# A change to a kernel

A Trainium2 kernel in raw Bass. Each change is traced through the code before it is run; then its result is given, and at the end why.

## The inputs

From the reference program:

~~~python
D_MODEL = 1024
BATCH = 1
SEQ = 1024
DEPTH = 1
DEC_BATCH = 8
DEC_SEQ = 1
PAST_LEN = 2048
PAGE_SIZE = 128
N_HEADS = 8
HEAD_DIM = 64
N_KV_HEADS = 2
GROUP = N_HEADS // N_KV_HEADS
ROT_DIM = HEAD_DIM // 4
ROPE_THETA = 500000.0
CMP_BLOCK = 32
CMP_STRIDE = 16
CMP_HIDDEN = 64
SEL_BLOCK = 64
N_SEL = 16
SEL_FORCE = 1.0e6
WINDOW = 512
Q_BLOCK = 128
D_RNN = D_MODEL
RNN_BLOCKS = 8
RNN_BW = D_RNN // RNN_BLOCKS
CONV_W = 4
RG_C = 8.0
N_EXPERTS = 64
TOP_K = 6
D_EXPERT = 256
D_SHARED = 256
ROUTED_SCALE = 2.5
MOE_BLOCK = 128
DN_ALPHA = (2.0 * DEPTH) ** 0.25
DN_BETA = (8.0 * DEPTH) ** -0.25
LN_EPS = 1e-5
Q_WIDTH = N_HEADS * HEAD_DIM
KV_WIDTH = 2 * N_KV_HEADS * HEAD_DIM
IN_SPLITS = (Q_WIDTH, KV_WIDTH, KV_WIDTH, KV_WIDTH, 3 * N_HEADS, D_RNN, D_RNN, D_MODEL, D_MODEL)
N_IN = sum(IN_SPLITS)
F32 = jnp.float32
kernel_name = 'hybrid_nsa_rglru_moe_deepnorm_step'
~~~

The reference program's inputs, by name, type and shape:

~~~text
x_prompt: float32 [1, 1024, 1024]
x_sample: float32 [8, 1, 1024]
cache_cmp_kv: float32 [1, 160, 128, 2, 2, 64]
cache_sel_kv: float32 [1, 160, 128, 2, 2, 64]
cache_win_kv: float32 [1, 8, 512, 2, 2, 64]
state_conv: float32 [1, 8, 3, 1024]
state_rnn: float32 [1, 8, 1024]
page_table: int32 [8, 16]
w_in: float32 [1, 1024, 5400]
conv_w: float32 [1, 4, 1024]
conv_b: float32 [1, 1024]
w_rg_a: float32 [1, 8, 128, 128]
b_rg_a: float32 [1, 1024]
w_rg_i: float32 [1, 8, 128, 128]
b_rg_i: float32 [1, 1024]
lru_lambda: float32 [1, 1024]
cmp_pos_k: float32 [1, 32, 64]
cmp_pos_v: float32 [1, 32, 64]
w_cmp_k1: float32 [1, 32, 64, 64]
w_cmp_k2: float32 [1, 64, 64]
w_cmp_v1: float32 [1, 32, 64, 64]
w_cmp_v2: float32 [1, 64, 64]
w_branch_attn: float32 [1, 512, 1024]
w_branch_rnn: float32 [1, 1024, 1024]
w_out: float32 [1, 1024, 1024]
ln1_g: float32 [1, 1024]
ln1_b: float32 [1, 1024]
w_router: float32 [1, 1024, 64]
router_bias: float32 [1, 64]
w_exp_gate: float32 [1, 64, 1024, 256]
w_exp_up: float32 [1, 64, 1024, 256]
w_exp_down: float32 [1, 64, 256, 1024]
w_sh_gate: float32 [1, 1024, 256]
w_sh_up: float32 [1, 1024, 256]
w_sh_down: float32 [1, 256, 1024]
ln2_g: float32 [1, 1024]
ln2_b: float32 [1, 1024]
~~~

## The kernel

This version passes the check below. Parts that the changes do not touch are left out, as marked.

~~~python
from contextlib import ExitStack
import numpy as np
import concourse.bass as bass
from concourse import mybir
F32 = mybir.dt.float32
I32 = mybir.dt.int32
U32 = mybir.dt.uint32
ALU = mybir.AluOpType
ACT = mybir.ActivationFunctionType
AX = mybir.AxisListType.X
P = 128
D = 1024
KT = D // P
# ... lines 14 to 101 left out
def attention_plan():
    units, per, qk, rel = [], {}, 0, 0
    G, lo = 0, 0
    for i in range(7, -1, -1):
        units.append(dict(i=i, kind="c", n=2, group=None, after=None))
        for j in range(4):
# ... lines 108 to 112 left out
            for p, (kind, c, t0, n) in enumerate(parts):
# ... lines 114 to 145 left out
def build(nc, a, o, x1_dram, y_dram):
    ctx = ExitStack()
    with ctx:
        arena = ctx.enter_context(nc.sbuf_tensor("arena", [P, 52736], F32))
# ... lines 150 to 276 left out
        s124 = [[at(20480, 4, P), at(20992, 4, P), at(21504, 4, P)], [at(22016, 4, P), at(41104, 4, P), at(41616, 4, P)]]
        OPERAND = {"wb": (RT, 4, [at(42400 + 2064 * m, 4, HT) for m in range(3)]),
                   "wa": (AT, 2, [at(48592 + 1032 * m, 2, HT) for m in range(3)]),
                   "in": (xT, 4, [at(12256, 4, HT), at(14320, 4, HT), at(50592, 4, HT)])}
        assert E0 + 8256 + 2 * NTOK == 41104
        def quarter(x, h, j):
            return x[:, h * HT + j * QT:h * HT + (j + 1) * QT]
        def quarters(x, j):
            return x.rearrange("p (t j c) -> p t j c", t=2, j=2)[:, :, j, :]
        x1T = at(4000, KT, NTOK)
        x1tok = at(12256, NT, D)
        xr = at(21472, 2, D)
        lnw = at(25568, 4, D)
        st = at(29664, 2, 16)
        wout = at(42400, KT, D)
        assert E0 == 30784 and E0 + 8256 + 3 * NTOK <= 42400
        wrt = at(29760, KT, NE)
        wsg = at(39040, KT, DE)
        wsu = at(50592, KT, DE)
        wsd = at(48192, 2, D)
        shT = at(21472, 2, NTOK)
        sil = at(41088, NTOK)
        HA = 23536
        sc = at(HA, NT, NE)
        Mm = at(HA + 576, NT, NE)
        idxf = at(HA + 1152, NT, 8)
        rb = at(HA + 1224, NE)
        selv = at(HA + 1288, NE)
        sel8 = at(HA + 1352, 8)
        wk = at(HA + 1360, 8)
        oh = at(HA + 1368, TOPK, NE)
        tmp6 = at(30272, TOPK, NE)
        tabf = at(30272, 2, P)
        cnt = at(45120, NT, NE)
        cum = at(45696, NT + 1, NE)
        pos = at(46336, NT, NE)
        lift = at(46912, NT, NE)
        nbl, cs, base, step8, ebase = (at(50240 + NE * k, NE) for k in range(5))
        ridx = at(42120, NE)
        dstf = at(42184, TOPK)
        blkf = at(42192, NT, 2, 8)
        tabb = at(42340, 4)
        at_row = at(45120, 2, TOPK, P)
        at_blk = at(46656, 2, TOPK, P)
        assert HA + 1368 + 384 <= 25568
        wex = arena[:, 30784:38976].rearrange("p (h s k n) -> p h s k n", h=2, s=2, k=KT)
        wexd = at(38976, 2, 2, D)
        up_w = [wex[:, :, 0], wex[:, :, 1], at(4000, 2, KT * DE).rearrange("p h (k n) -> p h k n", k=KT), at(12256, 2, KT * DE).rearrange("p h (k n) -> p h k n", k=KT)]
        down_w = [wexd[:, 0], wexd[:, 1], at(8096, 2, D), at(16352, 2, D)]
        s_set = [sem(f"wset{w}") for w in range(4)]
        xg = at(43072, 2, D)
        xgT = at(45120, 2, KT, P)
        hsl = at(47168, 2, DE)
        hh_ = at(47680, 2, DE)
        hT = at(48192, 2, 2, P)
        ysb = at(48704, 2, D)
        ACC0 = 16
        ACC = [ACC0, ACC0 + NTOK]
        y_rows = y_dram.rearrange("b p d -> (b p) d")[0:ACC0 + 2 * NTOK, :]
        acc_rows = [y_rows[r0:r0 + NTOK, :] for r0 in ACC]
        other = at(30784, NT, D)
        wtab = y_dram.rearrange("b p d -> (b p d) ()")[0:NTOK * 8, :]
        assert NTOK * 8 <= ACC0 * D
        pgidx = isb("pgidx", [P, BD])
        i8 = isb("i8", [P, 8], U32)
        dsti = isb("dsti", [P, 2, TOPK])
        rowb = isb("rowb", [P, 2, 8])
        slotall = isb("slotall", [P, P])
        tokall = isb("tokall", [P, P])
        idxs = isb("idxs", [P, 2])
        dsts = isb("dsts", [P, 2])
        izero = isb("izero", [P, 3])
        pause = isb("pause", [P, 2])
        blke = isb("blke", [1, P])
        nblk = isb("nblk", [1, 4])
        widx = rowb[:, 0, 0:2]
        wrow = at(29700, 2)
# ... lines 354 to 360 stand in the diff
        s_wtb = sem("wtb_in")
        cmpc_mm = sem("cmpc_mm")
        cmpc_ev = sem("cmpc_ev")
        x_turned = sem("x_turned")
        xT_ready = sem("xT_ready")
        tok_mm = sem("tok_mm")
        tok_ev = sem("tok_ev")
        rope_done = sem("rope_done")
        tok_turned = sem("tok_turned")
        tokT_ready = sem("tokT_ready")
        out_done = sem("out_done")
        s_w1 = sem("w1_in")
        cmp_mm = sem("cmp_mm")
        cmp_ev = sem("cmp_ev")
        qk_done = sem("qk_done")
        mx_done = sem("mx_done")
        exp_done = sem("exp_done")
        coef_done = sem("coef_done")
        scale_done = sem("scale_done")
        pt_done = sem("pt_done")
        pt_ev = [sem("pt_ev0"), sem("pt_ev1")]
        pv_done = sem("pv_done")
        o_ev = sem("o_ev")
        rel_done = sem("rel_done")
        fall_done = sem("fall_done")
        for name in ("gu_mm", "gu_free", "xg", "xgT_mm", "xgT_ev", "yd", "ix", "pg"):
            sem(name + "0"), sem(name + "1")
        for name in ("y_mm", "y_ev", "y_ev2", "hT_mm", "hT_ev", "sl_done"):
            sem(name)
        block = ctx.enter_context(nc.Block())
        PC = 8
        CT_BANKS = (5, 0, 6)
        WIN_AT = {2: (0, 1, 2), 3: (3, 4, 5), 4: (6, 7)}
        ct_at = {}
        for b in range(BD):
            for u in range(8):
                ct_at["c", b, u] = len(ct_at)
                if u in (3, 5, 7) and (u - 3) // 2 < len(WIN_AT.get(b - 1, ())):
                    ct_at["w", WIN_AT[b - 1][(u - 3) // 2]] = len(ct_at)
            if b == 6:
                ct_at["s"], ct_at["p"] = len(ct_at), len(ct_at) + 1
        NCT = len(ct_at)
        CMP_OUT, CMP_S, GROUP, PC_T, CMP_PV = 1, 3, 7, 9, 11
        SEL_U = 4 * BD
        HALF = [slice(0, 32), slice(32, 64)]
        col = [32 * (b % 2) + 8 * (b // 2) for b in range(BD)]
        SEL_BC = [(2 * (m // 8) + m % 2, m % 8 // 2) for m in range(4 * BD)]
        def window_seq(b, u):
            w = WIN_AT.get(b - 1, ())
            return w[(u - 3) // 2] if u in (3, 5, 7) and (u - 3) // 2 < len(w) else None
        GP = [slice(0, 64), slice(64, 128)]
        def rows_of(t):
            return P if t < NT - 1 else BD
        TAIL = [NT - 1] + list(range(NT - 1))
        ORDER = [NT - 1, NT - 2] + list(range(NT - 2))
        CT_AT = {j: 2 * (j - 2) for j in range(2, 6)}
        before = {n: 2 * NT + 3 * (2 + n // 2) + n + (1 if n % 2 == 0 else 3) for n in range(8)}
        ct_bank = [6 + before[n] % 2 for n in range(8)]
        GATE, UP = (2, 3, 1), (4, 5, 0)
        stream = []
        for n in range(KT):
            stream += [("in", C_U + n * P), ("in", C_G + n * P)]
        stream += [("in", C_A), ("in", C_B)]
        stream += [("wb", n * P) for n in range(KT)] + [("wa", n * P) for n in range(KT)]
        for n in range(1, KT):
            stream += [("in", C_A + n * P), ("in", C_B + n * P)]
        RING = 4
        due, filled = [], [0] * RING
        for b, (kind, _) in enumerate(stream):
            filled[b % RING] += 32 if kind == "wa" else 16
            due.append(filled[b % RING])
        s_ring = [sem(f"ring{k}") for k in range(RING)]
        SEL_IN = [(sem("sg0"), 16), (sem("sg1"), 16), (sem("pg0"), 80), (sem("pg1"), 80), (sem("pg0"), 96), (sem("pg1"), 96), (sem("sg0"), 32), (sem("sg1"), 32)]
        w_used = sem("w_used")
        PAIRS = [(2 * KT + 2 + 2 * i, stream[2 * KT + 2 + 2 * i][0]) for i in range(2 * KT - 1)]
        PROD, PEV, ADD = 7, 3, 5
        st_mm = sem("st_mm")
# ... lines 438 to 447 left out
        def _(sp):
            def x_tile(t):
                n = rows_of(t)
                src = a["x_prompt"][t * P:(t + 1) * P, :] if n == P else a["x_sample"]
                sp.dma_start(xin[0:n, t % 4, :], src).then_inc(s_x[t % 4], 16)
            sp.dma_start(ident, a["consts"][:, 0:P]).then_inc(s_load[0], 16)
            x_tile(0)
            for h in range(2):
                sp.dma_start(wta[:, 4 * h:4 * h + 4, 0:KV], a["w_in"][512 * h:512 * h + 512, QW:QW + KV].rearrange("(k p) n -> p k n", p=P)).then_inc(s_wta, 16)
            sp.dma_start(wta[:, :, KV:KV + 24], a["w_in"][:, QW + 3 * KV:TOKW].rearrange("(k p) n -> p k n", p=P)).then_inc(s_wta, 16)
            for t in range(1, 4):
                x_tile(t)
            for k in range(KT):
                sp.dma_start(wtb[:, k, 0:QW], a["w_in"][k * P:(k + 1) * P, 0:QW]).then_inc(s_wtb, 16)
                sp.dma_start(wtb[:, k, QW:QW + 2 * KV], a["w_in"][k * P:(k + 1) * P, QW + KV:QW + 3 * KV]).then_inc(s_wtb, 16)
            for t in range(4, NT):
                sp.wait_ge(x_turned, 2 * (t - 3))
                x_tile(t)
            sp.dma_start(arena[:, P:NCONST], a["consts"][:, P:NCONST]).then_inc(s_const, 16)
            for r in range(8):
                sp.dma_start(pgidx[r::8, :], a["page_table"].rearrange("b j -> j b"), allow_slow_non_contiguous=True).then_inc(sem("ptab_in"), 16)
            sp.wait_ge(x_turned, 2 * NT)
            for kv in range(2):
                w1 = a["w1k" if kv == 0 else "w1v"].rearrange("(m p q) d f -> q m d p f", m=2, p=8, q=2)
                for q in range(2):
                    for m in range(2):
                        sp.dma_start(W1[GP[q], kv, :, m * 64:m * 64 + 64], w1[q, m]).then_inc(s_w1, 16)
                sp.dma_start(W2[0:64, kv, :], a["w2k" if kv == 0 else "w2v"]).then_inc(s_w1, 16)
                for g in range(2):
                    sp.dma_start(crow[64:66, :, kv * P + g * 64:kv * P + g * 64 + 64],
                                 a["posk" if kv == 0 else "posv"].rearrange("(m s) d -> m s d", m=2)).then_inc(s_w1, 16)
            sp.wait_ge(cmpc_ev, 8)
            sp.dma_start(o["cmp_p"].rearrange("(t p) c -> p t c", p=P), kvraw[:, 1:9, 0:KV]).then_inc(out_done, 16)
            sp.wait_ge(out_done, 16)
            sp.dma_start(crow[0:64, :, :].rearrange("p s c -> p (s c)"), o["cmp_p"].rearrange("(n s) c -> n (s c)", s=16)).then_inc(s_w1, 16)
            sp.dma_start(o["win_s"][:, 0:WINDOW - 1, :], a["win"][:, 1:WINDOW, :]).then_inc(out_done, 16)
            sp.dma_start(o["conv_s"][:, 0:2, :], a["state_conv"][:, 1:3, :]).then_inc(out_done, 16)
            sp.wait_ge(rope_done, NT)
            sp.dma_start(o["sel_p"].rearrange("(t p) c -> p t c", p=P), kvraw[:, 1:9, KV:2 * KV]).then_inc(out_done, 16)
            sp.dma_start(o["win_p"].rearrange("(t p) c -> p t c", p=P), kvraw[:, 5:9, 2 * KV:3 * KV]).then_inc(out_done, 16)
            sp.dma_start(o["cmp_s"], kvraw[0:BD, 0, 0:KV]).then_inc(out_done, 16)
            sp.dma_start(o["sel_s"], kvraw[0:BD, 0, KV:2 * KV]).then_inc(out_done, 16)
            sp.dma_start(o["win_s"][:, WINDOW - 1, :], kvraw[0:BD, 0, 2 * KV:3 * KV]).then_inc(out_done, 16)
            for m in met:
                sp.wait_ge(m, 1)
            sp.wait_ge(out_done, 8 * 16)
            for b in range(BD):
                sp.dma_start(wKV[:, b, :, :], a["win"][b].rearrange("(t p) c -> p t c", p=P)).then_inc(sem("win_in"), 16)
            sv = sem("win_in")
            sp.wait_ge(sem("dk2_used"), 16)
            for b in range(2):
                sp.dma_start(early[b], a["w_in"][:, stream[b][1]:stream[b][1] + P].rearrange("(k p) n -> p k n", p=P)).then_inc(s_ring[b], 16)
            sp.wait_ge(sem("dk2_used"), 24)
            sp.dma_start(wra, a["w_rg_a"].rearrange("n c d -> c n d")).then_inc(sv, 16)
            sp.dma_start(wri, a["w_rg_i"].rearrange("n c d -> c n d")).then_inc(sv, 16)
            sp.dma_start(vrows[0:24], a["state_conv"].rearrange("b r (k c) -> (b r) k c", c=P)).then_inc(sv, 16)
            sp.dma_start(vrows[24:32], a["state_rnn"].rearrange("b (k c) -> b k c", c=P)).then_inc(sv, 16)
            sp.dma_start(vrows[32:36], a["conv_w"].rearrange("r (k c) -> r k c", c=P)).then_inc(sv, 16)
            for k, nm in enumerate(("conv_b", "b_rg_a", "b_rg_i", "lru_lambda")):
                sp.dma_start(vrows[36 + k:37 + k], a[nm].rearrange("r (k c) -> r k c", c=P)).then_inc(sv, 16)
            sp.wait_ge(sem("dk2_used"), SEL_U + 1)
            for b, (kind, c0) in enumerate(stream):
                if b < 2:
                    continue
                if b >= RING:
                    held = (b - RING - PAIRS[0][0]) // 2
                    sp.wait_ge(*((st_mm, 2 * PROD * (held + 1)) if held >= 0 else (w_used, b - RING + 1)))
                s = b % RING
                if kind == "wa":
                    for g in range(2):
                        sp.dma_start(ring[GP[g], s, 0:4, :],
                                     a["w_branch_attn"].rearrange("(g j d) n -> g d j n", g=2, j=4)[g, :, :, c0:c0 + P]).then_inc(s_ring[s], 16)
                else:
                    w = a["w_in"] if kind == "in" else a["w_branch_rnn"]
                    sp.dma_start(ring[:, s, :, :], w[:, c0:c0 + P].rearrange("(k p) n -> p k n", p=P)).then_inc(s_ring[s], 16)
                if b == 2 * KT + RING - 1:
                    sp.wait_ge(sem("vec_ev"), 3)
                    wide = lambda x: x.rearrange("r (k c) -> r k c", c=P)
                    sp.dma_start(wide(o["conv_p"]), orows[0:3]).then_inc(out_done, 16)
# ... lines 527 to 536 stand in the diff
                t = TAIL[m]
                n = rows_of(t)
                src = a["x_prompt"][t * P:(t + 1) * P, :] if n == P else a["x_sample"]
                sp.dma_start(xr[0:n, m % 2, :], src).then_inc(s_xin[m % 2], 16)
            x_in(0)
            x_in(1)
            for k, nm in enumerate(("ln1_g", "ln1_b", "ln2_g", "ln2_b")):
                sp.dma_start(lnw[:, k, :], a[nm].broadcast_to([P, D])).then_inc(sem("wrt_in"), 16)
            sp.dma_start(wrt, a["w_router"].rearrange("(k p) n -> p k n", p=P)).then_inc(sem("wrt_in"), 16)
            sp.dma_start(rb, a["router_bias"].broadcast_to([P, NE])).then_inc(sem("wrt_in"), 16)
            sp.dma_start(wsg, a["w_sh_gate"].rearrange("(k p) n -> p k n", p=P)).then_inc(s_load[3], 16)
            sp.dma_start(wsu, a["w_sh_up"].rearrange("(k p) n -> p k n", p=P)).then_inc(s_load[3], 16)
            for m, t in enumerate(TAIL):
                n = rows_of(t)
                if m + 2 < NT:
                    sp.wait_ge(sem("xr_used"), m + 1)
                    x_in(m + 2)
                sp.wait_ge(sem("x1_done"), m + 1)
                sp.dma_start(x1_dram[t * P:t * P + n, :], x1tok[0:n, t, :]).then_inc(sem("x1_out"), 16)
            sp.wait_ge(sem("mix_mm"), NT)
            sp.dma_start(wsd, a["w_sh_down"].rearrange("(k p) n -> p k n", p=P)).then_inc(s_load[2], 16)
            def gate_up_in(w, x):
                for h, name in enumerate(("w_exp_gate", "w_exp_up")):
                    sp.dma_start(up_w[w][:, h].rearrange("p k n -> p (k n)"),
                                 a[name][bass.ds(x, 1), :, :].rearrange("u (p k) n -> (u p) (k n)", p=P)).then_inc(s_set[w], 16)
            def down_in(w, x):
                sp.dma_start(down_w[w].rearrange("p k n -> p (k n)"),
                             a["w_exp_down"][bass.ds(x, 1), :, :].rearrange("u (p k) n -> (u p) (k n)", p=P)).then_inc(s_set[w], 16)
            for w in range(2):
                gate_up_in(w, w)
            sp.wait_ge(sem("held"), 4)
            for t in range(NT):
                n = rows_of(t)
                sp.dma_start(acc_rows[1][t * P:t * P + n, :], xg[0:n, 0, :]).then_inc(sem("set_out"), 16)
            sp.wait_ge(sem("M_done"), NT)
            sp.dma_start(wtab[0:SEQ * 8, :].rearrange("(t p k) o -> p t (k o)", p=P, k=8), wfin[:, 0:NT - 1, :]).then_inc(sem("set_out"), 16)
            sp.dma_start(wtab[SEQ * 8:NTOK * 8, :].rearrange("(p k) o -> p (k o)", k=8), wfin[0:BD, NT - 1, :]).then_inc(sem("set_out"), 16)
            sp.wait_ge(sem("shT_done"), 2)
            down_in(0, 0)
            sp.wait_ge(sem("sh_mm"), 4)
            gate_up_in(2, 2)
            down_in(2, 2)
            sp.wait_ge(sem("table_step"), 4)
            down_in(1, 1)
            for t in range(NT):
                n = rows_of(t)
                sp.wait_ge(sem("acc_done"), t + 1)
                sp.dma_start(acc_rows[0][t * P:t * P + n, :], x1tok[0:n, t, :]).then_inc(sem("x1_out"), 16)
            blocks = sp.value_load(nblk[0:1, 0:1], min_val=NE, max_val=NBLK)
            landed = [sp.value_load(nblk[0:1, 1 + s:2 + s], min_val=8 * NE, max_val=8 * NBLK) for s in range(2)]
            sp.wait_ge(sem("x1_out"), 32 * NT)
            gate_up_in(3, 3)
            down_in(3, 3)
            def spare_in(q, w):
                x = sp.value_load(blke[0:1, bass.ds(q * 4 + w, 1)], min_val=0, max_val=NE - 1)
                sp.wait_ge(sem(f"gu_mm{w % 2}"), q * 2 + w // 2)
                gate_up_in(w, x)
                sp.wait_ge(sem("y_mm"), q * 4 + w - 1)
                down_in(w, x)
            with sp.Fori(1, NE // 4) as q:
                for p in range(2):
                    experts = [sp.value_load(blke[0:1, bass.ds(q * 4 + 2 * p + s, 1)], min_val=0, max_val=NE - 1) for s in range(2)]
                    for s, x in enumerate(experts):
                        sp.wait_ge(sem(f"gu_mm{s}"), q * 2 + p)
                        gate_up_in(2 * p + s, x)
                    for s, x in enumerate(experts):
                        sp.wait_ge(sem("y_mm"), q * 4 + 2 * p + s - 1)
                        down_in(2 * p + s, x)
            for lo, hi in SPARE:
                with sp.If(blocks > 2 * lo):
                    with sp.Fori(lo // 2, hi // 2) as q:
                        with sp.If(q * 4 < blocks):
                            spare_in(q, 0)
                            with sp.If(q * 4 + 1 < blocks):
                                spare_in(q, 1)
                                with sp.If(q * 4 + 2 < blocks):
                                    spare_in(q, 2)
                                    with sp.If(q * 4 + 3 < blocks):
# ... lines 615 to 618 left out
            for (m, (s, _)), hi in zip(Y_IN.items(), list(Y_IN)[1:] + [NT]):
# ... lines 620 to 631 left out
        def _(pe):
# ... lines 633 to 705 left out
            pe.wait_ge(s_load[0], 16)
# ... lines 707 to 975 left out
            def product(b, bank, rhs, kts):
                w = early[b] if b < 2 else ring[:, b % RING]
                pe.wait_ge(s_ring[b % RING], due[b])
# ... lines 979 to 1014 left out
                        ins = pv(b, PTb[:, t, col[b]:col[b] + 8], v, last=t == NPG - 1)
            E.do(ins, sem("dk2_used"))
            pe.wait_ge(sem("vec_ev"), 1)
            product(1, 3, xT, KT)
            pe.wait_ge(sem("win_read"), 2)
            for h4 in range(2):
                ins = turn(PS[:, 6, h4 * P:(h4 + 1) * P], ob[:, h4 * P:(h4 + 1) * P], P)
            E.do(ins, sem("dt_done"))
            for n in range(KT):
                if n:
                    pe.wait_ge(sem("r_ev"), n)
                    product(2 * n, 0, xT, KT)
                    pe.wait_ge(sem("i_ev"), n)
                    product(2 * n + 1, 3, xT, KT)
                    pe.wait_ge(sem("stg_done"), n)
                    if n > 1:
                        pe.wait_ge(sem("stg_ev"), n - 1)
                    E.do(turn(PS[0:20, 6, 0:P], stg[:, :], P), sem("stg_T"))
                pe.wait_ge(sem("xc_done"), n + 1)
                for c in range(3):
                    ins = mm(PS[:, c, 0:CH], wra[:, n, :], xc[:, c * CH:(c + 1) * CH], start=True, stop=True)
                E.do(ins, sem("r_mm"))
                pe.wait_ge(sem("g_ev"), n + 1)
                for c in range(3):
                    ins = mm(PS[:, 3 + c, 0:CH], wri[:, n, :], xc[:, c * CH:(c + 1) * CH], start=True, stop=True)
                E.do(ins, sem("i_mm"))
            def pair(i):
                b, kind = PAIRS[i]
                rhs, kh, (t2, t3, t4) = OPERAND[kind]
                w1, w2 = ring[:, b % RING], ring[:, (b + 1) % RING]
                s1, s2, s4 = s124[i % 2]
                def prod(bank, lhs, l0, right, r0, c0, first):
                    for k in range(kh):
                        ins = mm(PS[:, bank, 0:QT], lhs[:, l0 + k, :], right[:, r0 + k, c0:c0 + QT],
                                 start=first and k == 0, stop=k == kh - 1, skip_group_check=True)
                    return ins
                for j in range(2):
                    u, bank, c0 = 2 * i + j, 4 * j, j * QT
                    c1 = HT + c0
                    if j == 0:
                        pe.wait_ge(s_ring[b % RING], due[b])
                        pe.wait_ge(s_ring[(b + 1) % RING], due[b + 1])
                    if i:
                        pe.wait_ge(st_ev, PEV * (u - 1))
                        pe.wait_ge(st_cb, ADD * (u - 2) + 1)
                    elif j == 0:
                        pe.wait_ge(sem("stg_done"), KT)
                        pe.wait_ge(sem("sg_done"), 1)
                    else:
                        pe.wait_ge(sem("sg_done"), 2)
                    E.do(prod(bank, w1, 0, rhs, 0, c0, True), st_mm)
                    E.do(prod(bank + 1, w1, kh, rhs, kh, c0, True), st_mm)
                    pe.wait_ge(sem("t_done"), T_AT[kind] + j + 1)
                    pe.wait_ge(sem("s_done"), i + 1)
                    if i:
                        pe.wait_ge(st_cb, ADD * (u - 1))
                    elif j == 0:
                        pe.wait_ge(sem("sg_done"), 2)
                    else:
                        pe.wait_ge(sem("stg_ev"), KT)
                    E.do(prod(bank + 2, s1, 0, rhs, 0, c1, True), st_mm)
                    pe.wait_ge(st_ev, PEV * u + 1)
                    E.do(prod(bank, s2, 0, t2, 0, c0, False), st_mm)
                    E.do(prod(bank + 3, w2, 0, t3, 0, c0, True), st_mm)
                    pe.wait_ge(st_ev, PEV * u + 2)
                    E.do(prod(bank + 2, s4, 0, rhs, kh, c1, False), st_mm)
                    pe.wait_ge(st_cb, ADD * u + 2)
                    ins = prod(bank + 3, w2, kh, t4, 0, c0, False)
                    E.do(ins, st_mm)
            pe.wait_ge(sem("r_ev"), KT)
            product(2 * KT, 0, xT, KT)
            pe.wait_ge(sem("i_ev"), KT)
            product(2 * KT + 1, 3, xT, KT)
            pe.wait_ge(sem("stg_done"), KT)
            pe.wait_ge(sem("stg_ev"), KT - 1)
            E.do(turn(PS[0:20, 6, 0:P], stg[:, :], P), sem("stg_T"))
            E.meet()
# ... lines 1092 to 1098 stand in the diff
                n = rows_of(t)
                pe.wait_ge(sem("x1_done"), m + 1)
                for hf in range(2):
                    gi = 2 * m + hf
                    if gi >= 2:
                        pe.wait_ge(sem("x1T_ev"), gi - 1)
                    for k in range(4):
                        ins = turn(PS[:, 4 + gi % 2, k * P:k * P + n], x1tok[0:n, t, (hf * 4 + k) * P:(hf * 4 + k + 1) * P], n)
                    E.do(ins, sem("x1_T"))
            def logits(m):
                t = TAIL[m]
                n = rows_of(t)
                if m == 0:
                    pe.wait_ge(sem("wrt_in"), 96)
                pe.wait_ge(sem("x1T_ev"), 2 * m + 2)
                if m >= 2:
                    pe.wait_ge(sem("lg_ev"), m - 1)
                for k in range(KT):
                    ins = mm(PS[0:n, 6 + m % 2, 0:NE], x1T[:, k, t * P:t * P + n], wrt[:, k, :], start=k == 0, stop=k == KT - 1)
                E.do(ins, sem("lg_mm"))
            def shared(hb, banks, w, c, k0=0, k1=KT):
                for k in range(k0, k1):
                    ins = mm(PS[:, banks[c], 0:CH], w[:, k, hb * P:(hb + 1) * P], x1T[:, k, c * CH:(c + 1) * CH], start=k == 0, stop=k == KT - 1)
                if c == 2:
                    E.do(ins, sem("sh_mm"))
            for k in range(KT):
                if k == KT - 1:
                    pe.wait_ge(sem("mg_done"), 2 * KT - 1)
                for q in range(4):
                    ins = mm(PS[32 * q:32 * q + BD, 0, 0:256], mT[:, k, SEQ:NTOK], wout[:, k, q * 256:(q + 1) * 256], start=k == 0, stop=k == KT - 1, skip_group_check=True)
            E.do(ins, sem("mix_mm"))
            for m in range(1, NT):
                t = TAIL[m]
                if m >= 2:
                    pe.wait_ge(sem("xr_used"), m - 1)
                for c in range(2):
                    for k in range(KT):
                        ins = mm(PS[:, 2 * (m % 2) + c, :], mT[:, k, t * P:(t + 1) * P], wout[:, k, c * 512:(c + 1) * 512], start=k == 0, stop=k == KT - 1)
                        if c and k == 3:
                            turn_x1(m - 1)
                    if c == 0 and m >= 2:
                        logits(m - 2)
                E.do(ins, sem("mix_mm"))
            logits(NT - 2)
            pe.wait_ge(s_load[3], 32)
            pe.wait_ge(sem("xr_used"), NT - 1)
            shared(0, GATE, wsg, 0)
            shared(0, GATE, wsg, 1, 0, 4)
            turn_x1(NT - 1)
            shared(0, GATE, wsg, 1, 4, KT)
            logits(NT - 1)
            pe.wait_ge(sem("x1T_ev"), 2 * NT)
            pe.wait_ge(sem("xr_used"), NT)
            shared(0, GATE, wsg, 2)
            def per_tile(bank, lhs):
                M2 = Mm.rearrange("p t e -> p (t e)")
                mm(PS[:, bank, :], lhs, M2[:, 0:512], start=True, stop=True)
                E.do(mm(PS[:, bank + 1, 0:NE], lhs, M2[:, 512:576], start=True, stop=True), sem("table_mm"))
            def hot(t):
                n = rows_of(t)
                pe.wait_ge(sem("hot_done"), t + 1)
                for k in range(TOPK):
                    ins = mm(PS[:, 6, 0:P], at_row[0:n, t % 2, k, :], at_blk[0:n, t % 2, k, :], start=t == 0 and k == 0, stop=t == NT - 1 and k == TOPK - 1)
                E.do(ins, sem("hot_mm"))
            def shared_down(t):
                n = rows_of(t)
                if t >= 2:
                    pe.wait_ge(sem("acc_done"), t - 1)
                for c in range(2):
                    for hb in range(2):
                        ins = mm(PS[0:n, 2 * (t % 2) + c, :], shT[:, hb, t * P:t * P + n], wsd[:, hb, c * 512:(c + 1) * 512], start=hb == 0, stop=hb == 1)
                E.do(ins, sem("shd_mm"))
            pe.wait_ge(sem("M_done"), NT)
            per_tile(4, const("ones"))
            pe.wait_ge(sem("lg_ev"), NT)
            per_tile(6, const("before"))
            pe.wait_ge(sem("cnt_ev"), 1)
# ... lines 1176 to 1188 left out
            pe.wait_ge(s_load[2], 16)
# ... lines 1190 to 1277 left out
            for t in range(NT):
                m, n = t, rows_of(t)
                if m in Y_IN:
                    pe.wait_ge(*Y_IN[m])
                if m >= 4:
                    pe.wait_ge(sem("normed"), m - 3)
                for c in range(2):
                    for k, rows in enumerate((x1tok, other)):
# ... lines 1286 to 1288 left out
        def _(act):
# ... lines 1290 to 1521 left out
            for i in range(2 * KT - 1):
                d1, d2 = targets(i)
                for j in range(2):
                    u, bank = 2 * i + j, 4 * j
                    act.wait_ge(st_mm, PROD * u + 1)
# ... lines 1527 to 1529 left out
                    act.wait_ge(st_mm, PROD * u + 3)
                    E.do(copy(quarter(d2, 1, j), PS[:, bank + 2, 0:QT]), st_ev)
                    act.wait_ge(st_mm, PROD * u + 4)
# ... lines 1533 to 1621 left out
        def _(dve):
# ... lines 1623 to 1901 left out
                    src = PS[GP[g], 6, 0:2 * P].rearrange("p (s q r) -> p r s q", s=2, q=4)[:, 4 * g:4 * g + 4, :, :]
                    E.step(V.tensor_copy(AT[GP[g], :, SEQ:NTOK].rearrange("p j (s q) -> p j s q", s=2), src))
            for n in range(KT):
                E.step(V.tensor_copy(ucs[:, :, 0:3], vec[:, n, 0:24].rearrange("p (b r) -> p b r", b=BD)))
                dve.wait_ge(sem("u_ev"), n + 1)
                if n:
                    dve.wait_ge(sem("i_mm"), n)
                cw = lambda k: vec[:, n, 32 + k:33 + k]
                E.do(ts(xc[:, 0:SEQ], ucb[:, 0:SEQ], cw(0), vec[:, n, 36:37], ALU.mult, ALU.add))
                E.step(ts(xc[:, SEQ:NTOK], ucs[:, :, 0], cw(0), vec[:, n, 36:37], ALU.mult, ALU.add))
                for k in range(1, 4):
                    E.do(stt(xc[:, 0:SEQ], ucb[:, k:k + SEQ], cw(k), xc[:, 0:SEQ], ALU.mult, ALU.add))
                    E.step(stt(xc[:, SEQ:NTOK], ucs[:, :, k], cw(k), xc[:, SEQ:NTOK], ALU.mult, ALU.add))
                if n:
                    dve.wait_ge(sem("stg_T"), n)
                E.do(V.tensor_copy(stg[:, 0:3], ucb[:, 1024:1027]))
                E.step(V.tensor_copy(stg[:, 3:11], ucs[:, :, 3]), sem("xc_done"))
                if n == 0:
                    decode_out()
                dve.wait_ge(sem("a_done"), n + 1)
                E.step(ts(vv, th, 1.0, None, ALU.add))
                E.step(V.reciprocal(vv, vv))
                E.step(stt(vv, th, 2.0, vv, ALU.mult, ALU.mult), sem("v_done"))
                E.step(tt(ii, ii, xc, ALU.mult))
                dve.wait_ge(sem("sq_done"), n + 1)
                E.step(tt(ii, ii, vv, ALU.mult))
                E.do(V.tensor_tensor_scan(hs[:, 0:SEQ], aa[:, 0:SEQ], ii[:, 0:SEQ], 0.0, ALU.mult, ALU.add))
                E.step(tt(hs[:, SEQ:NTOK], aa[:, SEQ:NTOK], vec[:, n, 24:32], ALU.mult))
                E.step(tt(hs[:, SEQ:NTOK], hs[:, SEQ:NTOK], ii[:, SEQ:NTOK], ALU.add))
                E.do(V.tensor_copy(stg[:, 11:20], hs[:, SEQ - 1:NTOK]))
                E.step(tt(RT[:, n, :], hs, gg[:, n % 2, :], ALU.mult), sem("stg_done"))
            def right_sums(kind, j):
                x, kh, (t2, t3, t4) = OPERAND[kind]
                c0, c1 = slice(j * QT, (j + 1) * QT), slice(HT + j * QT, HT + (j + 1) * QT)
                b11, b12, b21, b22 = x[:, 0:kh, c0], x[:, 0:kh, c1], x[:, kh:2 * kh, c0], x[:, kh:2 * kh, c1]
                E.step(tt(t3[:, :, c0], b22, b12, ALU.subtract))
                E.step(tt(b12, b12, b11, ALU.subtract))
                E.step(tt(t2[:, :, c0], b22, b12, ALU.subtract))
                E.step(tt(t4[:, :, c0], b21, t2[:, :, c0], ALU.subtract), sem("t_done"))
            def left_sums(i):
                b, kind = PAIRS[i]
                kh = OPERAND[kind][1]
                w1, w2 = ring[:, b % RING], ring[:, (b + 1) % RING]
                s1, s2, s4 = (s[:, 0:kh, :] for s in s124[i % 2])
                if i >= 2:
                    dve.wait_ge(st_mm, 2 * PROD * (i - 1))
                else:
                    dve.wait_ge(w_used, b - 2)
                dve.wait_ge(s_ring[b % RING], due[b])
                dve.wait_ge(s_ring[(b + 1) % RING], due[b + 1])
                E.step(tt(s1, w2[:, 0:kh, :], w2[:, kh:2 * kh, :], ALU.add))
                E.step(tt(s2, s1, w1[:, 0:kh, :], ALU.subtract))
                E.do(tt(w2[:, 0:kh, :], w1[:, 0:kh, :], w2[:, 0:kh, :], ALU.subtract))
                E.step(tt(s4, w1[:, kh:2 * kh, :], s2, ALU.subtract), sem("s_done"))
            def combine(i, j):
                d1, d2 = targets(i)
                u, bank = 2 * i + j, 4 * j
                dve.wait_ge(st_mm, PROD * u + 2)
                dve.wait_ge(st_ev, PEV * u + 1)
                E.do(tt(quarter(d1, 0, j), PS[:, bank + 1, 0:QT], quarter(d1, 0, j), ALU.add), st_cb)
                dve.wait_ge(st_mm, PROD * u + 5)
                dve.wait_ge(st_ev, PEV * u + 2)
                E.do(tt(quarter(d2, 1, j), PS[:, bank + 3, 0:QT], quarter(d2, 1, j), ALU.add), st_cb)
                dve.wait_ge(st_mm, PROD * u + 7)
                dve.wait_ge(st_ev, PEV * u + 3)
                E.do(tt(quarter(d2, 0, j), PS[:, bank + 3, 0:QT], quarter(d1, 1, j), ALU.add), st_cb)
                dve.wait_ge(st_cb, ADD * u + 2)
                E.do(tt(quarter(d2, 1, j), quarter(d2, 1, j), quarter(d1, 1, j), ALU.add), st_cb)
                E.step(tt(quarter(d1, 1, j), PS[:, bank + 2, 0:QT], quarter(d1, 1, j), ALU.add), st_cb)
            def merge(ya, yb, ga, gb):
                E.do(tt(ya, ya, ga, ALU.mult))
                E.step(tt(yb, yb, gb, ALU.mult))
                E.step(tt(yb, yb, ya, ALU.add), sem("mg_done"))
            right_sums("wb", 0)
            left_sums(0)
            right_sums("wb", 1)
            E.meet()
            for i in range(2 * KT - 1):
# ... lines 1980 to 1989 stand in the diff
                        merge(quarters(RT[:, n, :], j), quarters(mT[:, n, :], j), quarters(sg[:, 0, :], j), quarters(sg[:, 1, :], j))
                if i == 0:
                    dve.wait_ge(out_done, 12 * 16)
                    right_sums("wa", 0)
                    right_sums("wa", 1)
                if i == 4:
                    dve.wait_ge(sem("sg_done"), 2)
                    merge(RT[:, 0, :], mT[:, 0, :], sg[:, 0, :], sg[:, 1, :])
            E.meet()
            def stats(y, s):
                E.do(V.bn_stats(s[:, 0:6], y[:, 0:512]))
                E.step(V.bn_stats(s[:, 6:12], y[:, 512:1024]))
                E.step(V.bn_aggr(s[:, 12:14], s[:, 0:12]))
                E.step(ts(s[:, 13:14], s[:, 13:14], EPS, None, ALU.add), sem("var_done"))
            def choose(t):
                n = rows_of(t)
                dve.wait_ge(sem("lg_ev"), TAIL.index(t) + 1)
                E.step(tt(selv[0:n, :], sc[0:n, t, :], rb[0:n, :], ALU.add))
                E.step(V.max(sel8[0:n, :], selv[0:n, :]))
                E.step(V.max_index(i8[0:n, :], sel8[0:n, :], selv[0:n, :]))
                E.step(V.tensor_copy(idxf[0:n, t, :], i8[0:n, :]))
                one_hot(t)
                E.do(V.tensor_reduce(Mm[0:n, t, :], oh[0:n, :, :].rearrange("p k e -> p e k"), AX, ALU.add))
                E.step(tt(tmp6[0:n, :, :], oh[0:n, :, :], sc[0:n, t:t + 1, :].broadcast_to([n, TOPK, NE]), ALU.mult))
                E.step(V.tensor_reduce(wfin[0:n, t, 0:TOPK], tmp6[0:n, :, :], AX, ALU.add))
                E.step(V.tensor_reduce(wk[0:n, 0:1], wfin[0:n, t, 0:TOPK], AX, ALU.add))
                E.step(V.reciprocal(wk[0:n, 1:2], wk[0:n, 0:1]))
                E.step(ts(wfin[0:n, t, 0:TOPK], wfin[0:n, t, 0:TOPK], wk[0:n, 1:2], ROUTED_SCALE, ALU.mult, ALU.mult), sem("M_done"))
            def one_hot(t):
                n = rows_of(t)
                E.step(tt(oh[0:n, :, :], const("exp", n).unsqueeze(1).broadcast_to([n, TOPK, NE]),
                          idxf[0:n, t, 0:TOPK].unsqueeze(2).broadcast_to([n, TOPK, NE]), ALU.is_equal))
            E.do(V.memset(Mm[:, NT - 1, :], 0.0))
            E.step(V.memset(wfin.rearrange("p t k -> p (t k)"), 0.0))
            for m, t in enumerate(TAIL):
                n = rows_of(t)
                y, s = x1tok[0:n, t, :], st[0:n, m % 2, :]
                dve.wait_ge(sem("mix_mm"), m + 1)
                dve.wait_ge(s_xin[m % 2], 32 + 16 * (m // 2 + 1))
                if m == 0:
                    dve.wait_ge(sem("mix_ev"), 1)
                    E.step(stt(y, xr[0:n, 0, :], ALPHA, y, ALU.mult, ALU.add), sem("xr_used"))
                else:
                    E.step(stt(y.rearrange("p (a b) -> p a b", a=2), xr[0:n, m % 2, :].rearrange("p (a b) -> p a b", a=2), ALPHA,
                               PS[0:n, 2 * (m % 2):2 * (m % 2) + 2, :], ALU.mult, ALU.add), sem("xr_used"))
                stats(y, s)
                if m == 0:
                    dve.wait_ge(sem("wrt_in"), 96)
                E.step(stt(y, y, s[:, 12:13], lnw[0:n, 0, :], ALU.subtract, ALU.mult))
                dve.wait_ge(sem("std_done"), m + 1)
                E.step(V.reciprocal(s[:, 15:16], s[:, 14:15]))
                E.do(stt(y, y, s[:, 15:16], lnw[0:n, 1, :], ALU.mult, ALU.add), sem("x1_done"))
                if m == 1:
                    dve.wait_ge(sem("wrt_in"), 96)
                if m >= 1:
                    choose(TAIL[m - 1])
            choose(TAIL[NT - 1])
            dve.wait_ge(sem("cnt_ev"), 1)
            E.do(V.memset(cum[:, 0, :], 0.0))
            E.step(ts(ebase, const("exp"), 128.0, None, ALU.mult))
            for t in range(NT):
                E.step(tt(cum[:, t + 1, :], cum[:, t, :], cnt[:, t, :], ALU.add))
            total = cum[:, NT, :]
            E.step(ts(nbl, total, 128.5, None, ALU.is_gt))
            for k in range(2, 9):
                E.step(stt(nbl, total, 128.0 * k + 0.5, nbl, ALU.is_gt, ALU.add))
            E.step(V.tensor_tensor_scan(cs, const("ones")[:, 0:NE], nbl, 0.0, ALU.mult, ALU.add))
            E.step(tt(base, cs, nbl, ALU.subtract))
            E.step(ts(base, base, float(NE - 1), 128.0, ALU.add, ALU.mult))
            E.step(tt(step8, base, ebase, ALU.subtract))
            dve.wait_ge(sem("table_mm"), 2)
            E.do(tt(pos[:, 0:8, :], cum[:, 0:8, :], PS[:, 6, :].rearrange("p (t e) -> p t e", e=NE), ALU.add))
            E.step(tt(pos[:, 8, :], cum[:, 8, :], PS[:, 7, 0:NE], ALU.add), sem("rank_done"))
            E.step(stt(lift, pos, 127.5, step8.unsqueeze(1).broadcast_to([P, NT, NE]), ALU.is_gt, ALU.mult))
            E.step(tt(pos, pos, lift, ALU.add))
            E.step(tt(pos, pos, ebase.unsqueeze(1).broadcast_to([P, NT, NE]), ALU.add))
            def hidden(hb):
# ... lines 2067 to 2171 left out
        def _(pool):
# ... lines 2173 to 2180 left out
            for k, u in enumerate(UNITS):
# ... lines 2182 to 2291 left out
def kernel(**inputs):
# ... lines 2293 to 2307 left out
    for name in ("w_in", "conv_w", "w_rg_a", "w_rg_i", "w_branch_attn", "w_branch_rnn", "w_out", "w_router",
# ... lines 2309 to 2325 left out
~~~

## The check

Each version is built for the chip and then run in the instruction-level simulator with its race detector on. The run must end, and the outputs must be finite and agree with the reference within bounds. A version can fail by a data race, a semaphore race, a deadlock, NaN or inf, wrong values, a read of memory that it has not written, or a refusal by the build. The simulator fills memory that was never written with NaN and refuses most reads of bytes that still belong to an earlier tile. The race detector takes semaphore waits and drains, with what follows from them, as order. Queue order serves between TensorE's matmuls and transposes, except in the row-tile case below; on another engine it does not order a compute instruction's write after an earlier compute instruction's read, whatever the distance. It also counts as data races, when nothing orders them, two engines on one PSUM bank and 32-partition quadrant, reads included; two matmuls from different row tiles of one tiling mode into one bank and quadrant; and two Pool instructions in which different Q7 cores both read or both write the same 16 partitions, the cores being counted from each operand's start partition. A wait on an engine's compute instruction covers its earlier compute instructions. Most reads of SBUF or PSUM bytes last written under another tensor's name are refused, padding included.

## Change 1, to the kernel above

~~~diff
--- before.py
+++ after.py
@@ -354,7 +354,7 @@
         met = [sem("pe_met"), sem("act_met"), sem("dve_met")]
         s_load = [sem(f"load{k}") for k in range(5)]
         s_const = s_load[4]
-        Y_IN = {m: (s_load[k], (48, 48, 48, 64, 80)[k]) for k, m in enumerate((0, 1, 2, 4, 6))}
+        Y_IN = {m: (s_load[k], (48, 96, 48, 64, 80)[k]) for k, m in enumerate((0, 1, 2, 4, 6))}
         s_x = [sem(f"x_in{k}") for k in range(4)]
         s_xin = s_x[2:4]
         s_wta = sem("wta_in")
@@ -527,10 +527,10 @@
                     sp.dma_start(wide(o["conv_s"][:, 2, :]), orows[3:11]).then_inc(out_done, 16)
                     sp.dma_start(wide(o["rnn_p"]), orows[11:12]).then_inc(out_done, 16)
                     sp.dma_start(wide(o["rnn_s"]), orows[12:20]).then_inc(out_done, 16)
-                if b == PAIRS[8][0] + RING:
+                if PAIRS[8][0] + RING <= b < PAIRS[8][0] + RING + KT and b % 2:
                     sp.wait_ge(out_done, 12 * 16)
-                    sp.wait_ge(st_mm, 2 * PROD * 8)
-                    sp.dma_start(wout, a["w_out"].rearrange("(k p) n -> p k n", p=P)).then_inc(s_load[1], 16)
+                    w0 = b - PAIRS[8][0] - RING - 1
+                    sp.dma_start(wout[:, w0:w0 + 2, :], a["w_out"][w0 * P:(w0 + 2) * P, :].rearrange("(k p) n -> p k n", p=P)).then_inc(s_load[1], 16)
             for m in met:
                 sp.wait_ge(m, 3)
             def x_in(m):
@@ -1092,7 +1092,7 @@
             for i in range(2 * KT - 1):
                 pair(i)
             E.arrive()
-            pe.wait_ge(s_load[1], 16)
+            pe.wait_ge(s_load[1], 64)
             pe.wait_ge(sem("mg_done"), 2 * KT - 2)
             def turn_x1(m):
                 t = TAIL[m]
@@ -1980,10 +1980,10 @@
                 if i == 8:
                     right_sums("in", 0)
                     right_sums("in", 1)
-                if i < 2 * KT - 2:
-                    left_sums(i + 1)
                 for j in range(2):
                     combine(i, j)
+                    if j == 0 and i < 2 * KT - 2:
+                        left_sums(i + 1)
                     if i >= 8:
                         n = i - 7
                         dve.wait_ge(sem("sg_done"), 2 + 2 * (i - 8) + j + 1)
~~~

### Trace

1. Hunks.
 - H1: the `Y_IN` threshold on `s_load[1]` goes from 48 to 96.
 - H2: the one `wout` DMA (columns 42400 to 50592 of the arena) becomes several two-k pieces. They are issued at odd b in a window, and the wait `st_mm >= 2 * PROD * 8` is dropped.
 - H3: the PE wait on `s_load[1]` goes from 16 to 64.
 - H4: `left_sums(i + 1)` (ring slots, `s124`, `s_done`) moves from before both combines to between `combine(i, 0)` and the second j.

2. H2, which trips fire. The stream has 16 + 2 + 8 + 8 + 14 = 48 entries. `PAIRS[8][0]` is 2*8 + 2 + 16 = 34, so the window is 38 <= b < 46, and odd b gives 39, 41, 43, 45. All lie below 48. `w0 = b - 34 - 4 - 1` gives 0, 2, 4, 6. The pieces are `wout[:, 0:2]`, `2:4`, `4:6`, `6:8`, from rows 0:256 up to 768:1024. Each source rearranges to [128, 2, 1024] and each destination has that shape. All eight k tiles are written once, with no gap or overlap.

3. H2, the dropped wait. Does a piece land on operands still being read? `wout` covers 42400..50592. The "wb" sums are at 42400 + 2064m, ending at 48592, and the "wa" sums run from 48592 to 51688. Pairs 0..3 are "wb", 4..7 are "wa". Pairs 0..7 are finished at `st_mm` = 112. At b = 39 the ring wait comes first: held = (35 - 18)//2 = 8, so `st_mm >= 2*7*9 = 126`. At b = 41 held is 9, giving 140; at 43 it is 154; at 45 it is 168. Each exceeds 112, so the removed wait was already implied. The DVE writes and reads in `right_sums` are covered too, because PE waited on `t_done` before the products counted there.

4. Do the "in" operands collide? They sit at 12256, 14320 and 50592, each 4*516 = 2064 wide. The third starts exactly where `wout` ends. The `s124` buffers end at 22528 and 42128, below 42400. There is no overlap. The `out_done >= 192` wait is retained before every piece, and nothing is issued earlier than in the old version (b = 38).

5. Could SP stall the ring? `out_done` 192 needs 8 + 4 DMAs, the last four issued at b = 19. DVE itself waits for the same value at i = 0, so by b = 39 it is reached. The ring DMA for b is issued before the piece in the same iteration. No wait in the window looks at anything that needs `wout`, so no cycle arises here.

6. H3, the count. Four pieces of 16 make 64, and PE waits for 64 before using `wout`. Several DMAs share one semaphore, and the Trainium skill's page on DMA warns that intermediate values do not say which bytes have landed; here the wait is for the full total. Could a foreign increment fill it? The other printed increments of this semaphore belong to the final stage through `Y_IN`, whose loads SP issues after waits such as `mix_mm >= NT`, and those need PE past this wait.

7. H1, the total. The old value 48 was 16 for `wout` plus 32. The new value is 64 + 32 = 96. Is index 1 the right one? k = 1 pairs with m = 1 and value tuple entry 1, which is `s_load[1]`. Three of the others check against their printed early use: `s_load[0]` has ident 16 + 32 = 48, `s_load[2]` has wsd 16 + 32, and `s_load[3]` has 32 + 32 = 64. The issue lines of that stage are left out, but their own increments are untouched. A hidden further waiter on `s_load[1]` cannot be checked.

8. H4, first trip, i = 0. `combine(0, 0)` needs `st_mm` 2, 5, 7 and `st_ev` 1, 2, 3. PE reaches 3 after `s_done >= 1`, which `left_sums(0)` gave before the loop. It reaches 7 after `st_cb >= 2`, from the first two adds of that same combine. So `combine(0, 0)` completes without `left_sums(1)`. Then `left_sums(1)` waits `w_used >= 20 - 2 = 18`, produced by the products of b = 16 and 17 before the pairs, and ring data for b = 20, 21, gated by `w_used` 17 and 18. `combine(0, 1)` needs `s_done >= 1` only. It closes.

9. H4, middle trip, i = 5. `combine(5, 0)` is u = 10: `st_mm` 72, 75, 77. PE needs `s_done >= 6`, raised by `left_sums(5)` between `combine(4, 0)` and `combine(4, 1)`. `left_sums(6)` then waits `st_mm >= 2*7*5 = 70`, already passed, and the ring data of b = 30, 31, which SP issues after `st_mm >= 70`. PE meanwhile runs u = 11, whose waits include `st_cb >= 5*10 = 50` (the end of `combine` at u = 9), then its own 5*11 + 2 = 57. None asks for `s_done` 7 until pair 6, whose third product takes it. `left_sums(6)` precedes `combine(5, 1)` in DVE order, and neither its `st_mm` wait nor its ring data depends on pair 6.

10. Last trips. At i = 13 `left_sums(14)` runs and `s_done` reaches 15. At i = 14 the guard `i < 2 * KT - 2` is false. PE at pair 14 wants 15. The guard sits under `j == 0`, so each sum runs once, and the count matches.

11. H4, memory. Does the later position let a buffer be overwritten while read? `left_sums(i + 1)` writes `s124[(i + 1) % 2]`, last read by pair i-1, finished at 14i, which the wait states (for i = 0 there is no earlier pair, and `E.meet()` stands before the loop). It alters w2 in the slots of pair i+1; PE reads w2 only in product five, after `s_done`. SP refills those slots after `st_mm >= 14(i + 2)`, which lies behind PE's `s_done` wait; `s_done` rides on the last DVE instruction and covers the earlier ones.

12. Neighbours on DVE. `combine` touches d1, d2 and PSUM; `left_sums` touches the ring and `s124`, all disjoint by the printed addresses as far as shown (`targets` is left out). For 8 <= i < 14 `merge` for j = 0 now directly follows `left_sums`, and its `sg_done` wait is 3 + 2(i - 8). The printed PE pair code does not itself wait for `mg_done`. The body of `E.step` is left out; `left_sums` both starts and ends with it, as it did, so adjacent chains keep their ordering. At i = 8 `right_sums("in", ...)` still precedes `combine(8, 0)`, which PE's `t_done` wait needs.

13. Weighing. No fault is met. The riskiest new access is the first `wout` piece over the old "wb" sums without its explicit wait; the ring wait `2 * PROD * (held + 1)` = 126 closes it. The moved `left_sums` is closed by `st_mm >= 14i` before and `s_done` after. The residual risk is a hidden user of `s_load[1]`. The forecast is that the version passes.

Verdict before the run: it passes the check (chance of passing: 94 in 100).

### Result

The version passed the check. It also gave the right result on a Trainium2 chip.

## Why change 1 passed

A near version failed with a data race:

~~~text
RaceCondition: Single-core race (core 0)
READ(arena) without proper synchronization with prior op WRITE(arena) that updates load1 to 80, but this READ only waited on load1 >= 64. The prior op is SDMA packets on HWDGE queue of SP (qSPDynamicHW) engines 0,1,2,3,4,5,6,7,8,9,10,11,12,13,14,15 (#386 on engine 0).
Prior Instruction I-851 :  SP DMACopy out=[dt.float32@arena_set+13280:[[52736, 128], [1, 1024]]] in=[dt.float32@expert_rows_set+147456:[[1024, 128], [1, 1024]]] queue=qSPDynamicHW mode=Copy oob_is_err=True cce_op=AluOpType.bypass single_packet=False ant_dge_precooked=True  update:S[load1]+=16
[cut]
~~~

From that version to this one:

~~~diff
--- before.py
+++ after.py
@@ -355,5 +355,5 @@
         s_load = [sem(f"load{k}") for k in range(5)]
         s_const = s_load[4]
-        Y_IN = {m: (s_load[k], (48, 48, 48, 64, 80)[k]) for k, m in enumerate((0, 1, 2, 4, 6))}
+        Y_IN = {m: (s_load[k], (48, 96, 48, 64, 80)[k]) for k, m in enumerate((0, 1, 2, 4, 6))}
         s_x = [sem(f"x_in{k}") for k in range(4)]
         s_xin = s_x[2:4]
~~~

The version holds because every waiter on `s_load[1]` was moved with its increments. Splitting `wout` into four DMAs, at b = 39, 41, 43 and 45, raises its share of `load1` from 16 to 64. PE waits 64 for the weights. The two later loads for m = 1 then take the count to 80 and 96, and `Y_IN` now names 96.

The near version kept 48 there. PE had already seen 64, so `pe.wait_ge(*Y_IN[m])` added nothing at m = 1. The message shows this: the write takes `load1` to 80, while the read "only waited on load1 >= 64". Its destination, `arena_set+13280`, is 12256 + 1024, tile 1 of `x1tok`. The instruction that reads is cut off; it is likely the PE product over `x1tok`.

The deciding rule is the message's, that the read needs proper synchronization with the prior write; in this kernel that is the wait for the write's increment. The DMA page of the Trainium skill says likewise that only the full increment means the data landed.

The dropped `st_mm` wait of 112 is covered by ring waits of 126, 140, 154 and 168. The moved `left_sums(i + 1)` still finishes ahead of any product that needs it: `combine(i, 0)` needs only `s_done >= i + 1`, and the next is needed first by pair i + 1.

The trace in hindsight. The forecast was right. Steps 6 and 7 decided it: 4 × 16 = 64, then 64 + 32 = 96. Steps 3 and 8 to 10 closed the dropped wait and the move.

Step 11 is false in "PE reads w2 only in product five": the seventh product also reads it, through `prod(bank + 3, w2, kh, t4, 0, c0, False)`. It too follows `s_done`.

Step 6 speaks of "the other printed increments" of this semaphore, but none is printed: only the loop header over `Y_IN` is. Step 7 inferred the two later loads of 16 from the old 48, since their lines are left out. The near message's step from 64 to 80 supports this, and the pass settles the doubt about another waiter on `s_load[1]` as far as the check sees. Step 12 leaned on the unseen `targets` and `E.step`.

To carry over. When one DMA is split into several on a semaphore that later loads also use, recount every threshold on that semaphore, the late ones too. A stale lower value lets the wait pass before the later data lands.
